# A change to a kernel

A Trainium2 kernel in raw Bass. Each change is traced through the code before it is run; then its result is given, and at the end why.

## The inputs

From the reference program:

~~~python
D_MODEL = 1024
BATCH = 1
SEQ = 256
DEPTH = 2
GRID_W = 64
CTX_LEN = 256
N_MIXERS = 2
N_POOL_LAYERS = (DEPTH + 1) // 2
N_DELTA_LAYERS = DEPTH // 2
NORM_EPS = 1e-6
POOL_WINDOWS = (2, 4, 8, 16)
N_POOL_GROUPS = 4
POOL_GROUP = D_MODEL // N_POOL_GROUPS
DN_HEADS = 8
DN_HEAD_DIM = D_MODEL // DN_HEADS
DN_CONV = 5
DN_CHUNK = 64
PEER_HEADS = 8
PEER_KEY_DIM = 256
PEER_N_KEYS = 128
PEER_N_EXPERTS = PEER_N_KEYS ** 2
PEER_TOPK = 16
PEER_BLOCK = 128
kernel_name = "hybrid_pool_deltanet_peer_dit"
_drawn_inputs = setup_inputs
def setup_inputs(seed: int = 0) -> dict:
    key = jax.random.key(seed)
    ks = jax.random.split(key, 24)
    D = D_MODEL
    f32 = jnp.float32
    nrm = lambda k, shape, s: jax.random.normal(k, shape, f32) * s
    dt = jnp.exp(jax.random.uniform(ks[13], (N_DELTA_LAYERS, 2, DN_HEADS), f32,
                                    minval=float(np.log(1e-3)), maxval=float(np.log(1e-1))))
    return {
        "x": nrm(ks[0], (BATCH, SEQ, D), 1.0),
        "c": nrm(ks[1], (BATCH, D), 1.0),
        "ctx": nrm(ks[2], (BATCH, CTX_LEN, D), 1.0),
        "c_ctx": nrm(ks[3], (D,), 1.0),
        "mod_w": nrm(ks[4], (DEPTH, D, 6 * D), 0.5 * D ** -0.5),
        "mod_b": nrm(ks[5], (DEPTH, 6 * D), 0.02),
        "norm1_g": 1.0 + nrm(ks[6], (DEPTH, D), 0.02),
        "norm2_g": 1.0 + nrm(ks[7], (DEPTH, D), 0.02),
        "pool_w": nrm(ks[8], (N_POOL_LAYERS, N_POOL_GROUPS, POOL_GROUP, POOL_GROUP), POOL_GROUP ** -0.5),
        "pool_scale": 1.0 + nrm(ks[9], (N_POOL_LAYERS, D), 0.1),
        "dn_w_in": nrm(ks[10], (N_DELTA_LAYERS, D, 4 * D + 4 * DN_HEADS), D ** -0.5),
        "dn_conv_w": nrm(ks[11], (N_DELTA_LAYERS, DN_CONV, 3 * D), DN_CONV ** -0.5),
        "dn_a_log": jnp.log(jax.random.uniform(ks[12], (N_DELTA_LAYERS, 2, DN_HEADS), f32, minval=1.0, maxval=16.0)),
        "dn_dt_bias": dt + jnp.log(-jnp.expm1(-dt)),
        "dn_norm_g": 1.0 + nrm(ks[14], (N_DELTA_LAYERS, DN_HEAD_DIM), 0.02),
        "dn_w_out": nrm(ks[15], (N_DELTA_LAYERS, D, D), D ** -0.5),
        "peer_wq": nrm(ks[16], (DEPTH, D, PEER_HEADS * PEER_KEY_DIM), D ** -0.5),
        "peer_keys": nrm(ks[17], (DEPTH, PEER_HEADS, 2, PEER_N_KEYS, PEER_KEY_DIM // 2), (PEER_KEY_DIM // 2) ** -0.5),
        "peer_u": nrm(ks[18], (DEPTH, PEER_N_EXPERTS, D), D ** -0.5),
        "peer_v": nrm(ks[19], (DEPTH, PEER_N_EXPERTS, D), 0.5),
        "final_g": 1.0 + nrm(ks[20], (D,), 0.02),
    }
def setup_inputs(seed=0):
    import zlib
    import numpy as np
    out = dict(_drawn_inputs(seed))
    spreads = {}
    factors = {'ctx': 3.055,
     'c_ctx': 4.378,
     'norm1_g': 4.146,
     'norm2_g': 3.287,
     'dn_norm_g': 8.0,
     'final_g': 2.952}
    for name, (base, spread) in spreads.items():
        noise = np.random.default_rng([zlib.crc32(name.encode()), seed]).standard_normal(out[name].shape)
        drawn = base * np.exp(spread * noise) if base else spread * noise
        out[name] = __import__('jax').numpy.asarray(drawn.astype(out[name].dtype))
    for name, factor in factors.items():
        out[name] = (out[name] * factor).astype(out[name].dtype)
    return out
~~~

## The kernel

This version passes the check below. Parts that the changes do not touch are left out, as marked.

~~~python
from contextlib import ExitStack
import numpy as np
import concourse.bass as bass
import concourse.mybir as mybir
F32 = mybir.dt.float32
F32R = mybir.dt.float32r
BF16 = mybir.dt.bfloat16
U32 = mybir.dt.uint32
ACT = mybir.ActivationFunctionType
ALU = mybir.AluOpType
AX = mybir.AxisListType
P = 128
D = 1024
NC = D // P
T = 256
# ... lines 16 to 20 left out
HEADS = 8
TOPK = 16
NKEYS = 128
# ... lines 24 to 33 left out
OCTET, QUAD = 8, 4
# ... lines 35 to 50 left out
def build(nc, a, out):
    ctx = ExitStack()
    with ctx:
        def sb(name, shape, dt=F32):
            return ctx.enter_context(nc.sbuf_tensor(name, shape, dt))
        def sem(name):
            return ctx.enter_context(nc.semaphore(name))
        buf = sb("buf", [P, NE, T])
        h_hi = sb("h_hi", [P, NC, T], F32R)
# ... lines 60 to 68 left out
        ident = sb("ident", [P, P])
        iota = sb("iota", [P, P])
        cols = sb("cols", [P, 5])
        eps, one, eps_q, inv_d, w_q = (cols[:, i:i + 1] for i in range(5))
# ... lines 73 to 81 left out
        def region(block, shape, dt=F32):
            n = int(np.prod(shape))
            if dt == BF16:
                n //= 2
            v = flat[:, block * T:block * T + n]
            if dt != F32:
                v = v.bitcast(dt)
            names = "abc"[:len(shape)]
            if len(shape) > 1:
                v = v.rearrange(f"p ({' '.join(names)}) -> p {' '.join(names)}",
                                **{c: s for c, s in zip(names[1:], shape[1:])})
            return v
# ... lines 94 to 113 left out
        c_parts = h_hi[:, 0, 0:4 * NC].rearrange("p (c b) -> p c b", b=4)
# ... lines 115 to 118 left out
        norm_std = [std, region(111, (T,)), std, region(57, (T,))]
        conv_x = region(8, (3 * HEADS, T))
        zs = region(32, (HEADS, T))
        conv_c = region(40, (2 * HEADS, T))
        cw = at(20512, 5, 3 * HEADS)
        w_ab = at(20640, NC, 4 * HEADS)
        ab_c = at(20896, 3, 4 * HEADS)
# ... lines 126 to 132 stand in the diff
        KT = at(16384, 2, HEADS, P)
        VT = at(18432, 2, HEADS, P)
        BE = at(21504, NV, CH)
        EE = at(22528, NV, 2, CH)
        X = at(24576, NV, CH)
        UM = at(25600, 2, HEADS, P)
        WT = at(27648, 2, 2, HEADS, CH)
        KG = at(29696, 2, HEADS, P)
        DA = at(31744, NV, CH)
        DC = X
        AE = {2: [g4[d][:, :, :].rearrange("p b t -> p (b t)").rearrange("p (a b) -> p a b", a=HEADS) for d in range(2)],
              3: [DA[:, HEADS * d:HEADS * d + HEADS, :] for d in range(2)]}
        QG = {2: at(12288, 2, 2, HEADS, CH), 3: at(6144, 2, 2, HEADS, CH)}
        bt = at(20480, 2, HEADS)
        ident_b = at(20640, CH).bitcast(BF16)
        amask_b = at(20704, 2 * P).bitcast(BF16)[:, 0:4 * CH].rearrange("p (a b) -> p a b", a=4)
        ctab = at(20832, 2, HEADS)
        logs = at(21120, 4, HEADS)
        tab = at(21248, 2, 2, 4, HEADS)
        ex = at(21376, 2, 2, 4, HEADS)
# ... lines 153 to 161 stand in the diff
        def full_mask(i):
            return masks[:, P * i:P * (i + 1)]
        def chunk_mask(i, n=1):
            o = 5 * P + CH * i
# ... lines 166 to 171 stand in the diff
        keys = region(80, (NQ, NKEYS))
        rt = region(88, (1024,))
        top_idx = region(93, (16, 3 * TOPK))
        top = [region(92, (16, TOPK))] + [top_idx[:, :, q * TOPK:(q + 1) * TOPK] for q in (2, 0, 1)]
        qT = region(96, (NQ, T))
        ytok = region(8, (NT, D))
        sq_c = region(16, (NC, T))
# ... lines 179 to 184 left out
        pY = ctx.enter_context(nc.psum_tensor("pY", [P, 4, 512], F32))
        pS_pair = ctx.enter_context(nc.psum_tensor("pS", [P, 2, 512], F32))
        pG_pair = ctx.enter_context(nc.psum_tensor("pG", [P, 2, 512], F32))
        pS = [pS_pair[:, i] for i in range(2)]
        pG = [pG_pair[:, i] for i in range(2)]
        banks = [pS[0], pS[1], pG[0], pG[1]]
        def by_head(bank):
            return bank.rearrange("p (h i) -> p h i", h=HEADS)
        ones_mean = inv_d[:, :].to_broadcast([P, P])
        q_weight = w_q[:, :].to_broadcast([P, P])
# ... lines 195 to 230 left out
        h_hi_ready = sem("h_hi_ready")
# ... lines 232 to 316 left out
        kg = sem("kg")
# ... lines 318 to 324 left out
        u_mm = sem("u_mm")
        u_sb = sem("u_sb")
        ws_mm = sem("ws_mm")
        vn = sem("vn")
        ds_mm = sem("ds_mm")
        s_upd = sem("s_upd")
# ... lines 331 to 339 stand in the diff
        KD = 2 * L0
        NKV = 2 * HEADS
        K2 = KD + NKV + NIN + NC
        E2 = 2 * (NQ + NE)
        E3 = E2 + NKV + NIN + NC
        class Chain:
# ... lines 346 to 352 left out
            def link(self, ins):
                self.mark(ins)
                self.wait()
            def mark(self, ins):
                self.n += 1
                ins.then_inc(self.s, 1)
# ... lines 359 to 361 left out
        def _(sp):
# ... lines 363 to 368 left out
            sp.dma_start(ident[:, :], a["ident"]).then_inc(ident_in, 16)
# ... lines 370 to 414 left out
        def _(act):
            s = nc.scalar
            tables = [0]
            def preload(func):
                s.activation(table[:, tables[0] % 10:tables[0] % 10 + 1], eps[:, :], func)
                tables[0] += 1
# ... lines 421 to 423 left out
            def norm(k, x, wait):
                wait()
                s.activation(norm_sq[k] if k < 4 else sq_c if k == 4 else sq, x, ACT.Square).then_inc(squares, 1)
                if k not in (3, 4, 5):
                    norm_root(k)
            def norm_root(k):
# ... lines 430 to 432 left out
                s.activation(norm_std[k] if k < 4 else std_c if k == 4 else std, pG[1 if k < 3 else 0][:, 0:T], ACT.Sqrt,
                             bias=eps[:, :]).then_inc(std_ready, 1)
            def split_hi(n, k0, j):
# ... lines 436 to 440 left out
                s.copy(hi[slot][:, :, :], raw[slot][:, :, :]).then_inc(hi_ready, 1)
            def h_high(src):
                for q in range(2):
                    s.copy(h_hi[:, 4 * q:4 * q + 4, :], src[:, 4 * q:4 * q + 4, :]).then_inc(h_hi_ready, 1)
            def peer(g, k0, e0, last):
                preload(ACT.Gelu)
                def q_blocks(b0, nb):
                    with act.Fori(0, nb // RING) as n:
                        for j in range(RING):
                            split_hi(n, k0 + b0, j + AHEAD)
                            act.wait_ge(block_done, RING * n + (k0 + b0 + j + 1 + RING))
                            s.copy(qT[:, bass.ds(RING * n + (b0 + j), 1), :], pS[j % 2][:, 0:T].unsqueeze(1)).then_inc(evacuated, 1)
# ... lines 453 to 464 left out
                def u_blocks(b0, nb):
                    with act.Fori(0, nb // RING) as n:
                        for j in range(RING):
                            split_hi(n, k0 + NQ + b0, j + AHEAD)
                            act.wait_ge(block_done, RING * n + (k0 + NQ + b0 + j + 1 + RING))
                            s.activation(buf[:, bass.ds(RING * n + (b0 + j), 1), :], pS[j % 2][:, 0:T].unsqueeze(1), ACT.Gelu).then_inc(evacuated, 1)
# ... lines 471 to 473 left out
                s.activation(top[0], top[0], ACT.Exp).then_inc(exp_done, 1)
                preload(ACT.Gelu)
                u_blocks(U_ROUTE, NE - RING - U_ROUTE)
                def gate_rows(n, o):
                    act.wait_ge(first_ready, 2 * n + (N_OCT * g + o + 1) if n is not None else N_OCT * g + o + 1)
                    for t in range(OCTET - ACT_GATED, OCTET):
                        tok = 16 * n + (8 * o + t) if n is not None else 8 * o + t
# ... lines 481 to 483 left out
                def gate_rows_at(n, o):
                    act.wait_ge(first_ready, OCTET * n + (N_OCT * g + o + 1))
                    for t in range(OCTET - ACT_GATED, OCTET):
                        for q in range(3):
                            i = s.activation(hots[o % 2][:, 1 + q, t, :], first_rows[:, o % 2, t, :], ACT.Copy,
                                             scale=picks[q][:, bass.ds(OCTET * OCTET * n + (OCTET * o + t), 1)])
                    i.then_inc(rows_gated, 1)
                def mod_row(n, i, h):
# ... lines 492 to 495 left out
                    s.copy(row_g, pY[0:2, i % 2, h * T:(h + 1) * T]).then_inc(row_ready, 1)
                act.wait_ge(parts_ready, g + 1)
                for j in range(RING):
# ... lines 499 to 501 left out
                    s.activation(buf[:, b, :], pS[j % 2][:, 0:T], ACT.Gelu).then_inc(evacuated, 1)
# ... lines 503 to 526 left out
                def v_body(n, b0, peel):
                    for j in range(RING):
                        b = RING * n + (b0 + j) if n is not None else b0 + j
                        act.wait_ge(block_done, b + (kv + 1))
                        s.copy(w_h(j), buf[:, bass.ds(b, 1), :] if n is not None else buf[:, b:b + 1, :]).then_inc(w_hi, 1)
# ... lines 532 to 539 left out
                s.copy(ytok[:, 0, :], pY[:, 0:2, :].rearrange("p a b -> p (a b)")).then_inc(y_tok, 1)
# ... lines 541 to 545 left out
            def mod_parts(*groups):
                for c in (RING * m + j for m in groups for j in range(RING)):
# ... lines 548 to 550 left out
                    s.copy(hi[c % RING][:, :, :].rearrange("p c e -> p (c e)"), mod_slot(c % MOD_RING).rearrange("p c e -> p (c e)")).then_inc(mod_hi, 1)
            def mod_rows(*groups):
                for m in groups:
                    act.wait_ge(mod_done, m * RING + RING + MOD_RING)
                    s.copy(row[m % 2], pS[m % 2][0:4, :]).then_inc(row_ready, 1)
            def to_sbuf(k, *groups):
                for w in groups:
                    act.wait_ge(z_mm, 4 * k + w + 1)
                    s.copy(z_tok[1 - k][:, w].rearrange("p r c -> p (r c)"), pY[:, w, :]).then_inc(z_sb, 1)
            act.wait_ge(silu_done, 1)
            cs = small[:, 128:128 + 2 * NC].rearrange("p (c b) -> p c b", b=2)
            s.copy(c_parts[:, :, 0:2], cs).then_inc(c_hi, 1)
# ... lines 563 to 565 left out
            s.activation(norm_sq[0], res[1], ACT.Square).then_inc(squares, 1)
# ... lines 567 to 574 left out
            s.activation(norm_sq[1], res[0], ACT.Square).then_inc(squares, 1)
# ... lines 576 to 596 left out
            for f in range(2):
                to_sbuf(1, 2 * f, 2 * f + 1)
                act.wait_ge(chunks_ready, 4 + 2 * f + 2)
                s.copy(h_hi[:, 4 * f:4 * f + 4, :], nrm[:, 4 * f:4 * f + 4, :]).then_inc(h_hi_ready, 1)
# ... lines 601 to 611 left out
            def conv_blocks(k0, e0, w0, dst, nb, after=(None, None)):
                def centre(n, i):
                    for j in range(RING):
# ... lines 615 to 617 left out
                        s.activation(dst[:, bass.ds(RING * n + (RING * i + j), 1), :], pY[:, j, 0:T].unsqueeze(1), ACT.Copy,
                                     scale=cw[:, 2, bass.ds(RING * n + (w0 + RING * i + j), 1)]).then_inc(tap_first, 1)
# ... lines 620 to 633 left out
            def to_z(n, j):
                s.activation(zs[:, bass.ds(RING * n + j, 1), :], pS[j % 2][:, 0:T].unsqueeze(1), ACT.Silu).then_inc(evacuated, 1)
# ... lines 636 to 643 left out
            s.activation(k_sq[0], conv_c[:, 0:HEADS], ACT.Square).then_inc(l2_sq, 1)
            def decay_logs():
                act.wait_ge(gl_x, 1)
                s.activation(ab_c[:, 2], ab_c[:, 2], ACT.Exp).then_inc(gl_e, 1)
                s.activation(gtmp, gtmp, ACT.Exp).then_inc(gl_e, 1)
                act.wait_ge(gl_e, 2)
                s.activation(gtmp, gtmp, ACT.Ln, bias=one[:, :]).then_inc(gl_e, 1)
            conv_blocks(KD + NKV, E2 + NKV, 0, conv_x, 3 * HEADS, (decay_logs, lambda: None))
            s.activation(k_sq[1], conv_x[:, HEADS:2 * HEADS], ACT.Square).then_inc(l2_sq, 1)
# ... lines 653 to 655 left out
            s.activation(logs, pG[1][:, P:P + 32].rearrange("p (a h) -> p a h", a=4), ACT.Ln, bias=eps[:, :], scale=float(D)).then_inc(logs_in, 1)
            preload(ACT.Exp)
            act.wait_ge(tabs_built, 1)
            s.activation(beta, lb_b, ACT.Exp).then_inc(beta_in, 1)
            def prepare(b, ph):
                if b % 2 == 0:
                    if b:
                        act.wait_ge(kg, b)
                    for t in range(2):
                        act.wait_ge(trans_mm, b + t + 1)
                        s.copy(KT[:, t], pY[:, 0:2, :].rearrange("p a (h i) -> p (a h) i", i=P)).then_inc(kt_sb, 1)
                act.wait_ge(tabs, b + 1)
                s.activation(ex[:, b % 2], tab[:, b % 2], ACT.Exp).then_inc(ex_ready, 1)
                act.wait_ge(be1, b + 1)
                for d in range(2):
                    x = BE[:, HEADS * d:HEADS * d + HEADS, :]
                    s.activation(x, x, ACT.Exp).then_inc(be2, 1)
                if ph:
                    act.wait_ge(ae1, b - 1)
                    for d in range(2):
                        s.activation(AE[b][d], AE[b][d], ACT.Exp).then_inc(ae2, 1)
                    act.wait_ge(qb_mm, 2 * (b - 2) + 1)
                    s.activation(QG[b][:, 0], pY[:, 0:2, :].rearrange("p c (h i) -> p c h i", i=CH), ACT.Exp).then_inc(er, 1)
                act.wait_ge(et_mm, b + 1)
                for d in range(2):
                    s.copy(EE[:, HEADS * d:HEADS * d + HEADS, 1, :], by_head(pG[d])).then_inc(et_sb, 1)
                if ph:
                    act.wait_ge(qb_mm, 2 * (b - 2) + 2)
                    s.activation(QG[b][:, 1], pY[:, 2:4, :].rearrange("p c (h i) -> p c h i", i=CH), ACT.Exp).then_inc(er, 1)
            def levels(b):
                for lv in range(4):
                    for gi, (d, q) in enumerate(GROUPS):
                        act.wait_ge(e_mm, 20 * b + 4 * lv + gi + 1)
                        g = HEADS * d + 4 * q
                        s.copy(EE[:, g:g + 4].rearrange("p v a i -> p (v a i)"), pY[:, gi, :]).then_inc(e_sb, 1)
                for q in range(2):
                    act.wait_ge(w_mm, 2 * b + q + 1)
                    for cc in range(2):
                        i = s.copy(WT[:, cc, :, 4 * q:4 * q + 4, :], pY[:, 2 * q + cc, :].rearrange("p (d h i) -> p d h i", d=2, h=4))
                    i.then_inc(wt_sb, 1)
            for b, (ph, tiles) in enumerate(BODIES):
                prepare(b, ph)
                levels(b)
            act.wait_ge(u_mm, 8)
# ... lines 700 to 724 stand in the diff
                split_hi(None, KD + NKV + NIN, j + AHEAD)
                if j:
                    act.wait_ge(y_res, j)
                    square(j - 1, j)
            act.wait_ge(y_res, NC)
            square(NC - 1, NC)
            norm_root(6)
            for f in range(2):
                act.wait_ge(normed, 6 + f + 1)
                for c in range(4 * f, 4 * f + 4):
                    i = s.activation(h_hi[:, c, :], nrm[:, c, :], ACT.Identity, bias=mods[:, 1, 3 * NC + c, 0:1])
                i.then_inc(h_hi_ready, 1)
# ... lines 737 to 742 left out
        def _(ve):
# ... lines 744 to 747 left out
            v.memset(inv_d[:, :], 1.0 / D).then_inc(ready, 1)
            v.memset(mark[:, 13:14], 0.0).then_inc(lo_ready, RING)
            def mods_add(L, c0, c1, cols):
                v.tensor_tensor(mods[:, L, c0:c1], cols.rearrange("p (a b) -> p a b", b=2),
                                small[:, L * NMOD + c0:L * NMOD + c1].unsqueeze(2).to_broadcast([P, c1 - c0, 2]),
                                ALU.add).then_inc(mod_ready, 1)
            def mods_scale(L, sub):
                scale = mods[:, L, (3 * sub + 1) * NC:(3 * sub + 2) * NC]
                g = small[:, 96 + (2 * L + sub) * NC:96 + (2 * L + sub + 1) * NC]
                link(v.scalar_tensor_tensor(scale, scale, 1.0, g.unsqueeze(2).to_broadcast([P, NC, 2]), ALU.add, ALU.mult))
# ... lines 758 to 761 left out
            def front_root(k, x):
                ve.wait_ge(std_ready, k + 1)
                link(v.reciprocal(norm_inv[k], norm_std[k]))
                link(v.tensor_tensor(norm_hn[k], x, norm_inv[k].unsqueeze(1).to_broadcast([P, NC, T]), ALU.mult))
# ... lines 766 to 773 left out
            def norm_x(part):
# ... lines 775 to 779 left out
                else:
                    for c in (2 * part - 4, 2 * part - 3):
                        ins = v.tensor_scalar(norm_out[3][:, c, :], norm_hn[3][:, c, :], mods[:, 0, 4 * NC + c, 0:1], mods[:, 0, 3 * NC + c, 0:1],
                                              ALU.mult, ALU.add)
                    if part == 5:
                        ins.then_inc(normed, 1)
            def norm_ctx(part):
# ... lines 787 to 791 left out
                else:
                    for c in (2 * part - 4, 2 * part - 3):
                        ins = v.tensor_scalar(nrm_c[:, c, :], hn_c[:, c, :], mods[:, 1, NC + c, 1:2], mods[:, 1, c, 1:2], ALU.mult, ALU.add)
                    if part == 5:
                        ins.then_inc(normed, 1)
            def norm(k, x, layer, sub, which):
# ... lines 798 to 800 left out
                for c in range(NC):
                    ins = v.tensor_scalar(nrm[:, c, :], hn[:, c, :], mods[:, layer, (3 * sub + 1) * NC + c, which:which + 1],
                                          mods[:, layer, 3 * sub * NC + c, which:which + 1], ALU.mult, ALU.add)
                ins.then_inc(normed, 1)
# ... lines 805 to 828 left out
            v.tensor_tensor(both_parts, ident[0:4, 0:2], ident[0:4, 2:4], ALU.add).then_inc(c_lo, 1)
# ... lines 830 to 860 left out
            def route_unit(u, n, part):
# ... lines 862 to 868 left out
                half = lambda x, hf: x[:, hf * NKEYS:(hf + 1) * NKEYS]
# ... lines 870 to 899 left out
            def peer(g, k0, e0, last):
# ... lines 901 to 960 left out
                def first_row(n, o):
                    tok = 16 * n + 8 * o if n is not None else 8 * o
                    v.tensor_tensor(spread(first_rows[:, o % 2], OCTET), octet_cols(), per_token(i1p, tok, OCTET), ALU.is_equal).then_inc(first_ready, 1)
                def gate_hots(n, o):
                    tok = 16 * n + 8 * o if n is not None else 8 * o
# ... lines 966 to 1011 left out
                def v_body(n, b0, peel):
                    for j in range(RING):
                        b = RING * n + (b0 + j) if n is not None else b0 + j
                        ve.wait_ge(w_hi, b + (NE * g + 1))
                        v.tensor_tensor(h_lo[:, j:j + 1, :], buf[:, bass.ds(b, 1), :] if n is not None else buf[:, b:b + 1, :],
                                        h_hi[:, j:j + 1, :].bitcast(F32), ALU.subtract).then_inc(w_lo, 1)
# ... lines 1018 to 1029 left out
            def post_steps():
# ... lines 1031 to 1039 left out
                def softmax_in(g):
                    link(v.tensor_copy(g16, val[:, :, 0]))
                    v.tensor_tensor(val, val, g16.unsqueeze(2).to_broadcast([P, 16, TOPK]), ALU.subtract).then_inc(exp_in, 1)
# ... lines 1043 to 1079 left out
            def h_low(k, src):
                for q in range(2):
                    c = slice(4 * q, 4 * q + 4)
                    ve.wait_ge(h_hi_ready, 2 * k + q + 1)
                    ins = v.tensor_tensor(h_lo[:, c, :], src[:, c, :], h_hi[:, c, :].bitcast(F32), ALU.subtract)
                ins.then_inc(h_split, 1)
# ... lines 1086 to 1100 left out
            def conv_section(c0, w0, dst, nb):
                with ve.Fori(0, nb // RING) as n:
                    ch.loop(n, RING * 3)
                    for j in range(RING):
                        ve.wait_ge(tap_first, RING * n + (c0 + j + 1))
                        for i in (0, 1, 3, 4):
                            t0, t1 = max(0, 2 - i), min(T, T + 2 - i)
                            o = dst[:, bass.ds(RING * n + j, 1), t0:t1].rearrange("p o t -> p (o t)")
                            ins = v.scalar_tensor_tensor(o, pY[:, j, t0 + i - 2:t1 + i - 2], cw[:, i, bass.ds(RING * n + (w0 + j), 1)],
# ... lines 1110 to 1112 left out
                        ins.then_inc(evacuated, 1)
# ... lines 1114 to 1123 left out
            rows = lambda i: ab_c[:, i:i + 1, :].to_broadcast([P, 4, 4 * HEADS])
            link(v.tensor_tensor(glog, pG[1][:, 0:P].rearrange("p (a b) -> p a b", a=4), rows(0), ALU.mult))
            link(v.tensor_tensor(glog, glog, rows(1), ALU.add))
# ... lines 1127 to 1129 left out
            v.tensor_copy(ident_b, ident[:, :])
# ... lines 1131 to 1133 left out
            link(v.tensor_tensor(glog, glog, gtmp, ALU.add))
# ... lines 1135 to 1143 left out
            v.memset(state[0], 0.0)
            v.memset(state[1], 0.0).then_inc(s_upd, 1)
# ... lines 1146 to 1152 left out
            v.tensor_tensor(lbr, lb_b, lr_b, ALU.add).then_inc(tabs_built, 1)
# ... lines 1154 to 1156 left out
            def spread_rows(dst, col, signal):
                for d in range(2):
                    i = v.tensor_tensor(dst[:, HEADS * d:HEADS * d + HEADS, :], eye.to_broadcast([P, HEADS, CH]),
                                        col[:, d].unsqueeze(2).to_broadcast([P, HEADS, CH]), ALU.mult)
                i.then_inc(signal, 1)
            def of_dir(x, d):
                return x[:, HEADS * d:HEADS * d + HEADS, :]
            def scan_vn(b, st, q):
                n = 4 * b + 2 * st + q
                ve.wait_ge(ws_mm, n + 1)
                x = UM[:, st, 4 * q:4 * q + 4, :]
# ... lines 1168 to 1187 stand in the diff
                tb = tab[:, b % 2]
                ve.wait_ge(small_mm, b + 1)
                if b > 1:
                    ve.wait_ge(ex_ready, b - 1)
                if b:
                    ve.wait_ge(be1, b)
# ... lines 1194 to 1197 left out
                v.tensor_tensor(tb[:, :, 0], sm[:, :, 0], lbr[:, b], ALU.add)
                v.tensor_copy(tb[:, :, 2:4], sm[:, :, 2:4])
                if ph:
# ... lines 1201 to 1206 left out
                if scan:
                    scan_vn(b - 1, 0, 0)
                    scan_vn(b - 1, 0, 1)
# ... lines 1210 to 1213 left out
                if scan:
                    scan_update(b - 1, 0, 0)
# ... lines 1216 to 1218 left out
                for d in range(2):
                    i = v.tensor_tensor(of_dir(BE, d), by_head(pY[:, d]), bt[:, d].unsqueeze(2).to_broadcast([P, HEADS, CH]), ALU.subtract)
                i.then_inc(be1, 1)
                if scan:
                    scan_update(b - 1, 0, 1)
# ... lines 1224 to 1228 left out
                link(v.tensor_tensor(BE, BE, eye.to_broadcast([P, NV, CH]), ALU.add))
# ... lines 1230 to 1232 left out
                if scan:
                    scan_vn(b - 1, 1, 0)
                    scan_vn(b - 1, 1, 1)
                if ph:
                    ve.wait_ge(w_mm, 2 * b)
                    spread_rows(DC, ctab, diag2)
                if scan:
                    scan_update(b - 1, 1, 0)
                if ph:
                    ve.wait_ge(arg2_mm, b - 1)
                    for d in range(2):
                        i = v.tensor_tensor(AE[b][d], by_head(pY[:, d]), bt[:, d].unsqueeze(2).to_broadcast([P, HEADS, CH]), ALU.subtract)
                    i.then_inc(ae1, 1)
                if scan:
                    scan_update(b - 1, 1, 1)
                if ph:
                    ve.wait_ge(kq_mm, b - 1)
                    for d in range(2):
                        ve.wait_ge(ae2, 2 * (b - 2) + d + 1)
                        i = v.tensor_tensor(AE[b][d], by_head(pY[:, 2 + d]), AE[b][d], ALU.mult)
                    i.then_inc(att, 1)
            def levels(b, ph):
                four = lambda bank: bank[:, 0:T].rearrange("p (h i) -> p h i", h=4)
                if ph:
                    ve.wait_ge(qb_mm, 2 * (b - 2) + 2)
                for lv in range(5):
                    for gi, (d, q) in enumerate(GROUPS):
# ... lines 1260 to 1263 left out
                        v.tensor_tensor(X[:, g:g + 4, :], four(banks[gi]), chunk_mask(C_LEV + 2 * lv + d).to_broadcast([P, 4, CH]), ALU.mult).then_inc(x_ready, 1)
                ve.wait_ge(ex_ready, b + 1)
                ve.wait_ge(beta_in, 1)
                for gi, (d, q) in enumerate(GROUPS):
                    g = HEADS * d + 4 * q
                    ve.wait_ge(e_mm, 20 * b + 16 + gi + 1)
                    per_row = lambda x: x[:, 4 * q:4 * q + 4].unsqueeze(2).to_broadcast([P, 4, CH])
                    v.tensor_tensor(X[:, g:g + 4, :], four(pY[:, gi]), per_row(ex[:, b % 2, d, 0]), ALU.mult)
                    v.tensor_tensor(BE[:, g:g + 4, :], four(pY[:, gi]), per_row(beta[:, b, d]), ALU.mult).then_inc(ew, 1)
                for q in range(2):
                    ve.wait_ge(u_mm, 2 * b + q + 1)
                    for st in range(2):
# ... lines 1276 to 1300 stand in the diff
                return v.tensor_scalar(hn[:, c, :], res[0][:, c, :], mods[:, 1, 4 * NC + c, 0:1], None, ALU.mult)
            for j in range(NC):
                split_lo(None, KD + NKV + NIN, j + AHEAD)
                ve.wait_ge(block_done, KD + NKV + NIN + j + 1 + RING)
                x = res[0][:, j, :]
                v.scalar_tensor_tensor(x, pS[j % 2][:, 0:T], gate1[:, j:j + 1], x, ALU.mult, ALU.add).then_inc(evacuated, 1)
# ... lines 1307 to 1312 left out
            link(v.reciprocal(inv_std, std))
            for f in range(2):
                c = slice(4 * f, 4 * f + 4)
                v.tensor_tensor(nrm[:, c, :], hn[:, c, :], inv_std.unsqueeze(1).to_broadcast([P, 4, T]), ALU.mult).then_inc(normed, 1)
            for f in range(2):
                ve.wait_ge(h_hi_ready, 2 * 5 + f + 1)
                for c in range(4 * f, 4 * f + 4):
                    ins = v.scalar_tensor_tensor(h_lo[:, c, :], nrm[:, c, :], mods[:, 1, 3 * NC + c, 0:1], h_hi[:, c, :].bitcast(F32),
                                                 ALU.add, ALU.subtract)
            ins.then_inc(h_split, 1)
            peer(2, K2, E3, True)
            ve.wait_ge(res_in, 48)
            for q in range(4):
                ve.wait_ge(y_chan, 3 + q)
                for c in (2 * q, 2 * q + 1):
                    i = v.scalar_tensor_tensor(res[0][:, c, :], y_chunk(c), mods[:, 1, 5 * NC + c, 0:1], res[0][:, c, :], ALU.mult, ALU.add)
                i.then_inc(fin_ready, 1)
            ve.wait_ge(fin_ready, 6)
            link(v.tensor_tensor(hn, res[0], fin_g2[:, :].unsqueeze(2).to_broadcast([P, NC, T]), ALU.mult))
            ve.wait_ge(std_ready, 8)
            link(v.reciprocal(inv_std, std))
            for f in range(2):
                c = slice(4 * f, 4 * f + 4)
                v.tensor_tensor(nrm[:, c, :], hn[:, c, :], inv_std.unsqueeze(1).to_broadcast([P, 4, T]), ALU.mult).then_inc(normed, 1)
        @block.gpsimd
        def _(pool):
# ... lines 1339 to 1378 left out
            for b, (ph, tiles) in enumerate(BODIES):
# ... lines 1380 to 1386 left out
                pool.wait_ge(kt_sb, 2 * (ph + 1))
# ... lines 1388 to 1392 left out
                i.then_inc(kg, 1)
# ... lines 1394 to 1401 left out
        def _(pe):
            t_ = nc.tensor
# ... lines 1404 to 1406 left out
            t_.matmul(pS[0][:, 0:2], ones_mean, inv_d[:, :].to_broadcast([P, 2]), start=True, stop=True).then_inc(mod_done, MOD_RING)
# ... lines 1408 to 1477 left out
            t_.matmul(pS[0][:, 0:2], ones_mean, inv_d[:, :].to_broadcast([P, 2]), start=True, stop=True).then_inc(block_done, RING)
            t_.matmul(pS[0][:, 0:2], ones_mean, inv_d[:, :].to_broadcast([P, 2]), start=True, stop=True).then_inc(evacuated, 2)
# ... lines 1480 to 1497 left out
            def peer(g, k0, e0, last):
# ... lines 1499 to 1593 left out
                def v_block(n, b0, j, first, lastb):
# ... lines 1595 to 1597 left out
                    for r in range(NT):
# ... lines 1599 to 1603 left out
                        for s_ in range(2):
                            mm = t_.matmul(pY[:, 2 * r + s_, :], w2, rows_of(hi[slot], s_), start=False, stop=lastb, skip_group_check=True)
# ... lines 1606 to 1612 left out
                for c in range(NC):
                    for r in range(NT):
                        bank = (pS, pG)[c // 4][c // 2 % 2] if g == 1 else pY[:, c // 2]
                        mm = t_.transpose(bank[:, (c % 2) * T + r * P:(c % 2) * T + (r + 1) * P],
                                          ytok[:, r, c * P:(c + 1) * P], ident[:, :])
# ... lines 1618 to 1624 left out
            def ab_project(k):
                for r in range(NT):
                    for c in range(NC):
                        mm = t_.matmul(pG[1][:, (2 * k + r) * 32:(2 * k + r + 1) * 32], (nrm if k else h_ctx)[:, c, r * P:(r + 1) * P], w_ab[:, c, :],
# ... lines 1629 to 1640 left out
            s_blocks(KD + NKV + 3 * HEADS, E2 + NKV + 3 * HEADS, RING)
            pe.wait_ge(l2_sq, 2)
            for i in range(4):
                for h in range(HEADS):
                    mm = t_.matmul(pG[1][:, P + HEADS * i + h:P + HEADS * i + h + 1], k_sq[i // 2][:, h, (i % 2) * P:(i % 2 + 1) * P], inv_d[:, :],
                                   start=True, stop=True, skip_group_check=True)
            mm.then_inc(l2_mm, 1)
# ... lines 1648 to 1655 stand in the diff
            def scan_ws(b, st, q):
                n = 4 * b + 2 * st + q
                pe.wait_ge(wt_sb, 2 * b + 2)
                pe.wait_ge(u_sb, 2 * b + 2)
                pe.wait_ge(s_upd, max(1, n))
                for hh in range(4):
                    for d in range(2):
                        cc, r = half(st, d)
                        mm = mm1(pS[q][r, P * hh:P * hh + P], WT[:, cc, d, 4 * q + hh, :], state[d][:, 4 * q + hh, :])
                mm.then_inc(ws_mm, 1)
            def scan_ds(b, st, q):
                n = 4 * b + 2 * st + q
                ph, tiles = BODIES[b]
                pe.wait_ge(vn, n + 1)
                pe.wait_ge(s_upd, n + 1)
                pe.wait_ge(kg, b + 1)
# ... lines 1672 to 1687 stand in the diff
                        h = 4 * q + hh
                        mm = mm1(pG[d][:, P * hh:P * hh + P], KG[r, d, h, :], UM[r, st, h, :])
                mm.then_inc(ds_mm, 1)
            def inner(b, d):
                ph, tiles = BODIES[b]
                kx = conv_x[:, HEADS:2 * HEADS] if ph else conv_c[:, 0:HEADS]
                t0 = tiles[d] * P
                return kx, [slice(t0 + CH * cc, t0 + CH * cc + CH) for cc in range(2)]
            def prepare(b, ph, tiles):
# ... lines 1697 to 1699 left out
                for d in range(2):
                    g_ = glog[:, tiles[d] + 2 * ph, 16 * d:16 * d + 8]
                    for k, m in enumerate((M_CUM + d, M_CHUNK, M_SEG, M_SEG + 1)):
                        o = 32 * d + 8 * k
                        mm = mm1(pY[:, 0, o:o + 8], full_mask(m), g_)
# ... lines 1705 to 1708 left out
                if b % 2 == 0:
                    kx, vx = (conv_x[:, HEADS:2 * HEADS], conv_x[:, 2 * HEADS:]) if ph else (conv_c[:, 0:HEADS], conv_c[:, HEADS:])
                    pe.wait_ge(tabs, b + 1)
                    for t in range(2):
# ... lines 1713 to 1715 left out
                        for h in range(HEADS):
                            t_.transpose(pY[:, h // 4, P * (h % 4):P * (h % 4) + P], kx[:, h, t * P:(t + 1) * P], ident[:, :])
                            mm = t_.transpose(pY[:, 2 + h // 4, P * (h % 4):P * (h % 4) + P], vx[:, h, t * P:(t + 1) * P], ident[:, :])
                        mm.then_inc(trans_mm, 1)
                pe.wait_ge(kt_sb, 2 * ph + 2)
                pe.wait_ge(vt_sb, 2 * ph + 2)
                for d in range(2):
                    kx, cols = inner(b, d)
                    for h in range(HEADS):
                        for cc, r in enumerate(HALVES):
                            mm = mm1(pY[r, 2 + d, CH * h:CH * h + CH], kx[:, h, cols[cc]], kx[:, h, cols[cc]])
# ... lines 1727 to 1766 left out
                if scan:
                    pe.wait_ge(s_upd, 4 * b + 1)
# ... lines 1769 to 1776 left out
            def levels(b, ph, tiles):
                pe.wait_ge(et_sb, 2 * b + 2)
                for lv in range(5):
                    for gi, (d, q) in enumerate(GROUPS):
# ... lines 1781 to 1783 left out
                        for hh in range(4):
                            for r in HALVES:
                                mm = mm1(banks[gi][r, CH * hh:CH * hh + CH], BE[r, g + hh, :], EE[r, g + hh, 1, :])
                        mm.then_inc(rp, 1)
                    if lv == 0 and ph:
                        pe.wait_ge(er, 2 * (b - 1))
                    for gi, (d, q) in enumerate(GROUPS):
                        g = HEADS * d + 4 * q
                        pe.wait_ge(x_ready, 20 * b + 4 * lv + gi + 1)
                        for hh in range(4):
                            for r in HALVES:
                                o = P * hh if lv < 4 else CH * hh
                                mm = mm1(pY[r, gi, o:o + CH], X[r, g + hh, :], EE[r, g + hh, 0, :])
                            if lv < 4:
                                for r in HALVES:
                                    mm = mm1(pY[r, gi, P * hh + CH:P * hh + P], EE[r, g + hh, 0, :], X[r, g + hh, :])
                        mm.then_inc(e_mm, 1)
                for q in range(2):
                    pe.wait_ge(ew, 4 * b + 2 * q + 2)
                    for d in range(2):
                        for hh in range(4):
                            for cc, r in enumerate(HALVES):
                                o = T * d + CH * hh
                                mm = mm1(pY[:, 2 * q + cc, o:o + CH], KT[r, tiles[d], 4 * q + hh, :], X[r, HEADS * d + 4 * q + hh, :])
                    mm.then_inc(w_mm, 1)
                    for d in range(2):
                        for hh in range(4):
                            for st in range(2):
                                _, r = half(st, d)
                                mm = mm1(banks[2 * q + st][r, P * hh:P * hh + P], BE[r, HEADS * d + 4 * q + hh, :], VT[r, tiles[d], 4 * q + hh, :])
# ... lines 1814 to 1816 left out
            for b, (ph, tiles) in enumerate(BODIES):
                prepare(b, ph, tiles)
                levels(b, ph, tiles)
            pe.wait_ge(wt_sb, 8)
            for st in range(2):
                for q in range(2):
                    scan_ws(3, st, q)
                for q in range(2):
# ... lines 1825 to 1843 stand in the diff
                return t_.matmul(pG[0][:, 0:T], ones_mean, sq[:, c, :], start=(c == 0), stop=(c == NC - 1), skip_group_check=True)
            for j in range(NC):
                s_block(None, KD + NKV + NIN, E3 - NC, j, pS[j % 2][:, 0:T], 2)
                if j >= 2:
                    square_sum(6 + j - 1, j - 2)
            for c in (NC - 2, NC - 1):
# ... lines 1850 to 1883 left out
def kernel(**x):
# ... lines 1885 to 1891 left out
    bias = np.stack([x["dn_dt_bias"][0], np.zeros((2, HEADS), np.float32)], 1).reshape(-1)
# ... lines 1893 to 1922 left out
~~~

## The check

Each version is built for the chip and then run in the instruction-level simulator with its race detector on. The run must end, and the outputs must be finite and agree with the reference within bounds. A version can fail by a data race, a semaphore race, a deadlock, NaN or inf, wrong values, a read of memory that it has not written, or a refusal by the build. The simulator fills memory that was never written with NaN and refuses most reads of bytes that still belong to an earlier tile.

## Change 1, to the kernel above

~~~diff
--- before.py
+++ after.py
@@ -126,7 +126,8 @@
         glog = at(20992, 4, 4 * HEADS)
         gtmp = at(21120, 4, 4 * HEADS)
         out_g = at(20500, 1)
-        o_acc = region(40, (HEADS, T))
+        o_tok = region(40, (2, HEADS, P))
+        o_ch = region(48, (HEADS, T))
         CH = P // 2
         NV = 2 * HEADS
         state = [at(14336 + 1024 * d, HEADS, P) for d in range(2)]
@@ -153,9 +154,10 @@
         tables = gT[:, :].rearrange("p (k b d h) -> p k b d h", k=4, b=4, d=2)
         lr_b, lb_b, lbr, beta = (tables[:, k] for k in range(4))
         k_sq = [region(84, (HEADS, T)), region(92, (HEADS, T))]
-        o_sqs = KT.rearrange("p a h t -> p (a h t)").rearrange("p (h t) -> p h t", h=HEADS)
+        o_sqs = KT
         q_sq = VT.rearrange("p a h t -> p (a h t)").rearrange("p (h t) -> p h t", h=HEADS)
-        o_inv = EE.rearrange("p v a i -> p (v a i)").rearrange("p (h t) -> p h t", h=HEADS)
+        o_stats = EE.rearrange("p v a i -> p (v a i)")[:, 0:5 * 2 * HEADS].rearrange("p (k s h) -> p k s h", k=5, s=2)
+        o_sum, q_sum, o_var, o_root, o_inv = (o_stats[:, k] for k in range(5))
         masks = gated1[:, :, :].rearrange("p a b -> p (a b)")
         M_CUM, M_CHUNK, M_SEG = 0, 2, 3
         C_EYE, C_STRICT, C_INCL, C_E0, C_LEV = 0, 1, 3, 5, 7
@@ -166,6 +168,11 @@
             return masks[:, o:o + CH * n].rearrange("p (a b) -> p a b", a=n)
         BODIES = [(b // 2, (b % 2, 1 - b % 2)) for b in range(4)]
         GROUPS = [(0, 0), (1, 0), (0, 1), (1, 1)]
+        def slot_of(b, st):
+            return (b + st) % 2
+        def slot_tokens(s, i):
+            t0 = P * s if i == 0 else P * (1 - s) + CH
+            return slice(t0, t0 + CH)
         def half(st, d):
             cc = st if d == 0 else 1 - st
             return cc, slice(CH * cc, CH * cc + CH)
@@ -331,9 +338,12 @@
         o_done = sem("o_done")
         q_sq_in = sem("q_sq_in")
         o_sq = sem("o_sq")
-        o_mm = sem("o_mm")
-        o_ln = sem("o_ln")
+        q_mm = sem("q_mm")
+        o_added = sem("o_added")
+        o_var_in = sem("o_var_in")
         o_std = sem("o_std")
+        o_scaled = sem("o_scaled")
+        o_T = sem("o_T")
         o_norm = sem("o_norm")
         y_res = sem("y_res")
         block = ctx.enter_context(nc.Block())
@@ -700,25 +710,31 @@
             s.activation(q_sq, conv_x[:, 0:HEADS], ACT.Square).then_inc(q_sq_in, 1)
             preload(ACT.Silu)
             kz = NKV + 3 * HEADS + RING
+            def o_square(st, q):
+                act.wait_ge(o_added, 2 * st + q + 1)
+                s_ = slot_of(3, st)
+                s.activation(o_sqs[:, s_, 4 * q:4 * q + 4], o_tok[:, s_, 4 * q:4 * q + 4], ACT.Square).then_inc(o_sq, 1)
+            def o_roots(st, q):
+                act.wait_ge(o_var_in, 2 * st + q + 1)
+                s_ = slot_of(3, st)
+                s.activation(o_root[:, s_, 4 * q:4 * q + 4], o_var[:, s_, 4 * q:4 * q + 4], ACT.Sqrt, bias=eps_q[:, :], scale=float(NC)).then_inc(o_std, 1)
             for j in range(RING):
                 split_hi(None, KD + kz, j + AHEAD)
                 act.wait_ge(block_done, KD + kz + j + 1 + RING)
                 s.activation(zs[:, RING + j:RING + j + 1, :], pY[:, 3, 0:T].unsqueeze(1), ACT.Silu).then_inc(evacuated, 1)
-            preload(ACT.Ln)
-            act.wait_ge(kg, 4)
-            for f in range(2):
-                act.wait_ge(s_upd, 1 + 15 + f)
-                s.activation(o_sqs[:, 4 * f:4 * f + 4], o_acc[:, 4 * f:4 * f + 4], ACT.Square).then_inc(o_sq, 1)
-            for f in range(2):
-                act.wait_ge(o_mm, f + 1)
-                s.activation(o_inv[:, 4 * f:4 * f + 4].rearrange("p h t -> p (h t)"), pY[:, 2 * f:2 * f + 2, :].rearrange("p a b -> p (a b)"),
-                             ACT.Ln, bias=eps_q[:, :], scale=float(NC)).then_inc(o_ln, 1)
-            act.wait_ge(o_ln, 2)
-            for f in range(2):
-                s.activation(o_inv[:, 4 * f:4 * f + 4], o_inv[:, 4 * f:4 * f + 4], ACT.Exp, scale=-0.5).then_inc(o_std, 1)
+                if j == 1:
+                    act.wait_ge(kg, 4)
+                    o_square(0, 0)
+                    o_square(0, 1)
+            preload(ACT.Sqrt)
+            o_roots(0, 0)
+            o_roots(0, 1)
+            for q in range(2):
+                o_square(1, q)
+                o_roots(1, q)
             for f in range(2):
                 act.wait_ge(o_norm, f + 1)
-                s.copy(h_hi[:, 4 * f:4 * f + 4, :], o_acc[:, 4 * f:4 * f + 4, :]).then_inc(h_hi_ready, 1)
+                s.copy(h_hi[:, 4 * f:4 * f + 4, :], o_ch[:, 4 * f:4 * f + 4, :]).then_inc(h_hi_ready, 1)
             def square(c0, c1):
                 s.activation(sq[:, c0:c1, :], res[0][:, c0:c1, :], ACT.Square).then_inc(squares, 1)
             for j in range(NC):
@@ -1168,20 +1184,49 @@
                 v.tensor_tensor(x, x, pS[q].rearrange("p (h t) -> p h t", h=4), ALU.subtract).then_inc(vn, 1)
             def scan_update(b, st, q):
                 n = 4 * b + 2 * st + q
-                ph, tiles = BODIES[b]
                 ve.wait_ge(ds_mm, n + 1)
                 ve.wait_ge(ex_ready, b + 1)
+                if BODIES[b][0]:
+                    add_output(b, st, q)
                 for d in range(2):
                     cc, _ = half(st, d)
-                    if ph:
-                        c0 = tiles[d] * P + CH * cc
-                        o = o_acc[:, 4 * q:4 * q + 4, c0:c0 + CH]
-                        v.tensor_tensor(o, o, pS[q][:, T * d:T * d + T].rearrange("p (h i) -> p h i", h=4), ALU.add)
                     for hh in range(4):
                         h = 4 * q + hh
                         i = v.scalar_tensor_tensor(state[d][:, h, :], state[d][:, h, :], ex[:, b % 2, d, 2 + cc, h:h + 1],
                                                    pG[d][:, P * hh:P * hh + P], ALU.mult, ALU.add)
                 i.then_inc(s_upd, 1)
+            def add_output(b, st, q):
+                ve.wait_ge(o_done, 4 * (b - 2) + 2 * st + q + 1)
+                x, y = o_tok[:, slot_of(b, st), 4 * q:4 * q + 4], pS[q].rearrange("p (h e) -> p h e", h=4)
+                if b == 2:
+                    v.tensor_copy(x, y)
+                else:
+                    v.tensor_tensor(x, x, y, ALU.add).then_inc(o_added, 1)
+            def output_stats(st, q):
+                s_ = slot_of(3, st)
+                c = slice(4 * q, 4 * q + 4)
+                ve.wait_ge(o_sq, 2 * st + q + 1)
+                link(v.tensor_reduce(o_sum[:, s_, c], o_sqs[:, s_, c], AX.X, ALU.add))
+                v.scalar_tensor_tensor(o_var[:, s_, c], o_sum[:, s_, c], inv_d[:, 0:1], q_sum[:, s_, c], ALU.mult, ALU.add).then_inc(o_var_in, 1)
+            def output_scaled(st, q):
+                s_ = slot_of(3, st)
+                c = slice(4 * q, 4 * q + 4)
+                ve.wait_ge(o_std, 2 * st + q + 1)
+                link(v.reciprocal(o_inv[:, s_, c], o_root[:, s_, c]))
+                x = o_tok[:, s_, c]
+                v.tensor_tensor(x, x, o_inv[:, s_, c].unsqueeze(2).to_broadcast([P, 4, P]), ALU.mult).then_inc(o_scaled, 1)
+            def output_gated(st, q):
+                s_ = slot_of(3, st)
+                c = slice(4 * q, 4 * q + 4)
+                ve.wait_ge(o_T, 2 * st + q + 1)
+                y = pY[:, 2 * st + q, :].rearrange("p (h t) -> p h t", h=4)
+                for i in range(2):
+                    tok = slot_tokens(s_, i)
+                    ins = v.scalar_tensor_tensor(o_ch[:, c, tok], y[:, :, CH * i:CH * i + CH], out_g[:, 0:1], zs[:, c, tok], ALU.mult, ALU.mult)
+                if st:
+                    ins.then_inc(o_norm, 1)
+                else:
+                    link(ins)
             def prepare(b, ph):
                 scan = b > 0
                 sm = pY[:, 0, 0:64].rearrange("p (d k h) -> p d k h", d=2, k=4)
@@ -1276,25 +1321,32 @@
                         i = v.tensor_copy(UM[:, st, 4 * q:4 * q + 4, :], banks[2 * q + st].rearrange("p (h t) -> p h t", h=4))
                     i.then_inc(u_sb, 1)
             for b, (ph, tiles) in enumerate(BODIES):
-                if b == 3:
-                    link(v.memset(o_acc, 0.0))
                 prepare(b, ph)
                 levels(b, ph)
-            for st in range(2):
-                for q in range(2):
-                    scan_vn(3, st, q)
-                for q in range(2):
-                    scan_update(3, st, q)
+            for q in range(2):
+                scan_vn(3, 0, q)
+            ve.wait_ge(q_mm, 1)
+            link(v.tensor_copy(q_sum, pY[:, 0, 0:2 * HEADS].rearrange("p (s h) -> p s h", s=2)))
+            for q in range(2):
+                scan_update(3, 0, q)
+            for q in range(2):
+                scan_vn(3, 1, q)
+            output_stats(0, 0)
+            output_stats(0, 1)
+            add_output(3, 1, 0)
+            output_scaled(0, 0)
+            output_scaled(0, 1)
+            output_stats(1, 0)
+            add_output(3, 1, 1)
+            output_scaled(1, 0)
             ve.wait_ge(evacuated, E3 + 2 - NC)
-            for f in range(2):
-                ve.wait_ge(o_sq, f + 1)
-                x = o_acc[:, 4 * f:4 * f + 4]
-                link(v.scalar_tensor_tensor(x, x, out_g[:, 0:1], zs[:, 4 * f:4 * f + 4], ALU.mult, ALU.mult))
-            for f in range(2):
-                ve.wait_ge(o_std, f + 1)
-                x = o_acc[:, 4 * f:4 * f + 4]
-                v.tensor_tensor(x, x, o_inv[:, 4 * f:4 * f + 4], ALU.mult).then_inc(o_norm, 1)
-            h_low(4, o_acc)
+            output_gated(0, 0)
+            output_stats(1, 1)
+            output_gated(0, 1)
+            output_scaled(1, 1)
+            output_gated(1, 0)
+            output_gated(1, 1)
+            h_low(4, o_ch)
             ve.wait_ge(lo_ready, KD + NKV + NIN + AHEAD + RING)
             def scaled(c):
                 ve.wait_ge(y_res, c + 1)
@@ -1648,8 +1700,18 @@
             def late_z(j):
                 k = NKV + 3 * HEADS + RING
                 s_block(None, KD + k, E2 + k, j, pY[:, 3, 0:T], 1)
-            def query_sums(k):
-                mm1(pY[:, k, :], q_weight, q_sq[:, 2 * k:2 * k + 2, :].rearrange("p a b -> p (a b)"), stop=False)
+            def query_sums():
+                for h in range(HEADS):
+                    for s_ in range(2):
+                        for i, r in enumerate(HALVES):
+                            mm = mm1(pY[r, 0, HEADS * s_ + h:HEADS * s_ + h + 1], q_sq[:, h, slot_tokens(s_, i)], w_q[:, :])
+                mm.then_inc(q_mm, 1)
+            def output_channels(st, q):
+                s_ = slot_of(3, st)
+                pe.wait_ge(o_scaled, 2 * st + q + 1)
+                for hh in range(4):
+                    mm = t_.transpose(pY[:, 2 * st + q, P * hh:P * hh + P], o_tok[:, s_, 4 * q + hh, :], ident[:, :])
+                mm.then_inc(o_T, 1)
             def mm1(o, l, x, start=True, stop=True):
                 return t_.matmul(o, l, x, start=start, stop=stop, skip_group_check=True)
             HALVES = [slice(0, CH), slice(CH, P)]
@@ -1672,16 +1734,17 @@
                 if ph:
                     pe.wait_ge(att, b - 1)
                     pe.wait_ge(qg, 2 * (b - 1))
-                    for d in range(2):
-                        cc, r = half(st, d)
-                        for hh in range(4):
-                            h = 4 * q + hh
-                            o = pS[q][:, T * d + CH * hh:T * d + CH * hh + CH]
-                            mm1(o, state[d][:, h, :], QG[b][:, d, cc, h, :], stop=False)
-                            mm = mm1(o, UM[r, st, h, :], AE[b][d][r, h, :], start=False)
-                        mm.then_inc(o_done, 1)
-                        if d == 0:
-                            pe.wait_ge(o_done, 2 * (n - 8) + 1)
+                    for hh in range(4):
+                        for d in range(2):
+                            cc, r = half(st, d)
+                            mm1(pS[q][r, P * hh:P * hh + P], QG[b][:, d, cc, 4 * q + hh, :], state[d][:, 4 * q + hh, :], stop=False)
+                    for hh in range(4):
+                        for d in range(2):
+                            _, r = half(st, d)
+                            mm = mm1(pS[q][r, P * hh:P * hh + P], AE[b][d][r, 4 * q + hh, :], UM[r, st, 4 * q + hh, :], start=False)
+                    mm.then_inc(o_done, 1)
+                    if n == 14 or n == 15:
+                        return
                 for hh in range(4):
                     for d in range(2):
                         _, r = half(st, d)
@@ -1825,19 +1888,14 @@
                     late_z(2 * st + q)
                     if st == 0 and q == 0:
                         pe.wait_ge(q_sq_in, 1)
-                        query_sums(0)
-                    elif st == 0:
-                        query_sums(1)
-                    elif q == 0:
-                        query_sums(2)
+                        query_sums()
                     scan_ds(3, st, q)
+                if st:
+                    output_channels(0, 0)
+                    output_channels(0, 1)
             pe.wait_ge(evacuated, E3 + 2 - NC)
-            query_sums(3)
-            for f in range(2):
-                pe.wait_ge(o_sq, f + 1)
-                for k in (2 * f, 2 * f + 1):
-                    mm = mm1(pY[:, k, :], ones_mean, o_sqs[:, 2 * k:2 * k + 2, :].rearrange("p a b -> p (a b)"), start=False)
-                mm.then_inc(o_mm, 1)
+            output_channels(1, 0)
+            output_channels(1, 1)
             pe.wait_ge(h_split, 5)
             def square_sum(count, c):
                 pe.wait_ge(squares, count)
~~~

### Trace

1. Hunks in order.
 - Layout: `o_acc` goes. `o_tok = region(40, (2, HEADS, P))` and `o_ch = region(48, (HEADS, T))` come in.
 - `o_sqs = KT`. `o_stats` takes 80 columns of EE, split into five [P, 2, 8] tables.
 - Helpers `slot_of` and `slot_tokens`.
 - Semaphores: `o_mm`, `o_ln` out; `q_mm`, `o_added`, `o_var_in`, `o_scaled`, `o_T` in.
 - ACT: squares and roots per (st, q); the waits on `s_upd` 16 and 17 go.
 - DVE functions: `scan_update` calls `add_output`; `output_stats`, `output_scaled`, `output_gated` are new.
 - DVE main: the `o_acc` memset goes; the last scan calls `scan_update(3, 0, q)` but only `add_output(3, 1, q)`.
 - PE helpers: `query_sums` writes pY bank 0 and `output_channels` transposes into pY.
 - PE `scan_ds`: output matmuls are token-major in `pS[q]`, in two passes, with a return for n = 14, 15.
 - PE tail: one `query_sums`, then four `output_channels`.

2. Layout. `region(40)` starts at 40·256 = 10240; `o_tok` is 2·8·128 = 2048 words, ending at 12288. `o_ch` covers 12288 to 14336, and state begins at 14336. Does `o_ch` hit live data? `QG[2]` is at 12288, 2048 words, the same range. Its last PE reader is `scan_ds(2, 1, 1)`, n = 11, and `o_ch` is first written in `output_gated(0, 0)`, after the waits on `ds_mm` for n = 12. `QG[3]` is at 6144 to 8192, clear of `zs` at 8192 to 10240. `conv_c` (10240 to 14336) serves bodies 0 and 1; `o_tok` is first written by `add_output(2, 0, 0)`, which runs in body 3. No live overlap is visible.

3. Slot mapping. Body 2 has tiles (0, 1). At st = 0, d = 0 takes cc = 0 of tile 0, tokens 0..63, on partitions 0..63; d = 1 takes cc = 1 of tile 1, tokens 192..255, on partitions 64..127. `slot_tokens(0, 0)` is 0..63 and `slot_tokens(0, 1)` is 128·1+64 = 192..255. Body 3 has tiles (1, 0); at st = 1 its slot is (3+1)%2 = 0, where d = 0 gives tokens 192..255 on the upper half and d = 1 gives 0..63 on the lower. These match. Body 2 fills both slots by `tensor_copy`, so the removed memset is not missed.

4. Scratch. `o_sqs` overwrites KT. PE reads KT before `w_mm`, and ACT has passed `act.wait_ge(u_mm, 8)`; pool's KG work is covered by `act.wait_ge(kg, 4)` at j == 1. EE's last readers are the level matmuls, finished before `q_mm`, and `q_sum` is written only after `ve.wait_ge(q_mm, 1)`. The stats slices are 16 columns each, disjoint per slot and q. Both close.

5. PSUM accumulation in `scan_ds`. The first pass, for hh 0..3 and both d, issues `mm1(pS[q][r, P * hh:P * hh + P], QG..., state..., stop=False)` with `start=True` by default. The second pass issues the UM products with `start=False`. Do the partial sums survive? All four column groups of one half lie in one 2 KiB bank and the same quadrants. The Trainium skill (PSUM) states that a starting matmul clears the written bits of the whole bank over the quadrants it writes, and that a later matmul without it overwrites where the bit is clear. For r = 0..63: hh = 0 sets columns 0..127; hh = 1 clears those bits and sets 128..255; and so on. After the pass only columns 384..511 have bits set. The second pass then overwrites columns 0..383 with the UM product, losing the state product for three heads of four, and adds only for hh = 3. The old code followed each starting matmul at once by its accumulating partner. This gives finite wrong values from body 2 on, without an error of its own.

6. `pS[q]` reuse. `scan_ws(n)` writes it, `scan_vn` reads it and raises `vn`, `scan_ds(n)` waits `vn >= n + 1` and overwrites it, then `add_output` waits `o_done >= 4 * (b - 2) + 2 * st + q + 1`. For b = 2 this is 1..4 and for b = 3 it is 5..8; `scan_ds` now raises `o_done` once per call, 8 in all. Next, `scan_ws(3, 1, q)` needs `s_upd >= 14 + q`, which means update 12 + q is done. These counts agree.

7. Count of `s_upd`. `v.memset(state[1], 0.0).then_inc(s_upd, 1)` gives 1. Each `scan_update` ends with `i.then_inc(s_upd, 1)`, so after update n the value is n + 2. The old ACT waits, `1 + 15 + f` = 16 and 17, agree: update 14 gives 16 and update 15 gives 17. In the new version, bodies 1 to 3 call four updates each for b - 1 = 0..2, twelve in total (n = 0..11), so the value is 13. The tail calls `scan_update(3, 0, q)`: n = 12 gives 14, n = 13 gives 15. After that the DVE calls `add_output(3, 1, 0)` and `add_output(3, 1, 1)`, whose only increment is `.then_inc(o_added, 1)`. The final value is 15.

8. Who waits for more? `scan_ds` keeps, before its `if ph:`, the unchanged lines `pe.wait_ge(vn, n + 1)` and `pe.wait_ge(s_upd, n + 1)`. By trips:
 - n = 0 needs 1, given by the memset.
 - n = 12 needs 13, given by update 11.
 - n = 13 needs 14, given by update 12.
 - n = 14 needs 15, given by update 13, so it passes and raises `o_done` to 7.
 - n = 15 needs 16, formerly given by update 14, which no longer runs.
 Can the early return avoid it? `if n == 14 or n == 15: return` stands after the output matmuls, so after the wait. The PE tail still calls `scan_ds(3, st, q)` for st = 1, q = 1, with n = 12+2+1 = 15. PE stops there with `s_upd` at 15.

9. The rest of the cycle. DVE goes through `add_output(3, 1, 0)` (`o_done` 7), the scaled and stats steps, then waits `o_done >= 8` in `add_output(3, 1, 1)`. Only `scan_ds` n = 15 raises it to 8. PE never reaches `output_channels(0, 0)` either, so `o_T` stays 0. No DVE instruction after this point raises `s_upd`, so even letting DVE run on would not free PE. ACT waits for `o_added >= 4` in `o_square(1, 1)`. No printed line elsewhere increments `s_upd`, and the former waits of 16 and 17 fit exactly the 1 + 16 increments counted.

10. Remaining places. `q_sum` is copied from pY bank 0 before DVE scales anything, and the transposes into that bank wait for `o_scaled`; this orders them. `late_z` uses bank 3, and `output_channels(1, 1)` comes after `evacuated`. `output_scaled` reads `o_inv` after a link. `output_stats` reads one PSUM-free pair plus a [P, 1] scalar, legal operands for VectorE. The transposes' operands are F32 from SBUF into F32 PSUM. Nothing further is found.

11. Weighing. Two faults stand. The cleared written bits would give wrong finite values in three heads of four, but these show only in a comparison of outputs. The missing increment is certain on every schedule: PE needs `s_upd` 16 and the total is 15, so the run never ends and no output is compared. The forecast is a hang at `scan_ds(3, 1, 1)`, with wrong values hidden behind it.

Verdict before the run: it deadlocks (chance of passing: 2 in 100).

### Result

The version deadlocked.

~~~text
DeadlockException: Deadlock detected!
simulate(): machine quiescent with 12 timeline(s) still parked — deadlock:
  The program has branches, so an instruction said to be still to come may never run.
  Core 0: PE is stuck at I-15588 (EventSemaphore, just before kernel.py:1716): s_upd (Sem222) is 15 and must be >= 16. Everything found on this core that adds to it has run; DVE I-7360 (TensorScalarPtr, kernel.py:1195) is the last in program order.
  Core 0: SP is stuck at I-16626 (FusedRegOps, just before kernel.py:398): lo_ready (Sem105) is 598 and must be >= 599. DVE I-7422 (TensorTensor, kernel.py:873) would add 1, but comes 21 instructions after I-7388, where DVE is stuck; 65 more instructions would add to it.
  Core 0: ACT is stuck at I-3671 (Activation, kernel.py:716): o_added (Sem227) is 3 and must be >= 4. DVE I-7388 (TensorTensor, kernel.py:1204) wou
~~~

## Trying a fix

Steps 7 to 9 found the hang: PE at I-15588 needs `s_upd` 16, while update 13 leaves it at 15. Updates 14 and 15 are gone by design, so the last wait must ask for 15. Step 5's cleared written bits also need each starting matmul's partner before the next start in the same bank and quadrants.

~~~diff
--- before.py
+++ after.py
@@ -1730,5 +1730,5 @@
                 ph, tiles = BODIES[b]
                 pe.wait_ge(vn, n + 1)
-                pe.wait_ge(s_upd, n + 1)
+                pe.wait_ge(s_upd, min(n + 1, 15))
                 pe.wait_ge(kg, b + 1)
                 if ph:
@@ -1739,7 +1739,4 @@
                             cc, r = half(st, d)
                             mm1(pS[q][r, P * hh:P * hh + P], QG[b][:, d, cc, 4 * q + hh, :], state[d][:, 4 * q + hh, :], stop=False)
-                    for hh in range(4):
-                        for d in range(2):
-                            _, r = half(st, d)
                             mm = mm1(pS[q][r, P * hh:P * hh + P], AE[b][d][r, 4 * q + hh, :], UM[r, st, 4 * q + hh, :], start=False)
                     mm.then_inc(o_done, 1)
~~~

Only n = 15 changes its wait. Update 13 has then finished the state that its output reads, and `vn` 16 frees `pS[1]`; no state product follows. Each starting matmul is now completed before the next one clears the bits, and the two directions write different quadrants. `o_done` still reaches 8, which releases DVE, ACT and `output_channels`. The tail past this point has not yet run, so an ordering fault there is the remaining risk. Chance of passing: 86 in 100.

The patched version passed the check.

The run confirms that the program now ends and its outputs agree with the reference; it was not run on a chip. The patch cures both faults: `min(n + 1, 15)` waits for the last state update that still runs, and the paired matmuls keep their sums. It gives up the two separate passes over hh and d. Both hunks were run together, so neither is proven alone. No other printed place needs mending.

## Why change 1 failed

The deciding rule is that a wait above the sum of all increments never passes; it comes from the code and the message. An early return placed after such a wait does not help. Before the change, `scan_update(3, 1, 0)` supplied the increment. A chip would hang too: the Trainium skill (Debugging Trainium Hangs) names an unsatisfiable semaphore wait as a cause.

For the second fault, a starting matmul clears the bits over its bank and quadrants, so its partner has to come before the next start there.

The trace in hindsight. Steps 7, 8 and 9 decided it, and the first message confirms their counts. Step 9's claim about other increments rested partly on left-out lines; the message settles it.

Step 5's second fault agrees with the rule of the Trainium skill's PSUM page, but its wrong values were not seen, because the hang came first.

To carry over. When a change drops the last calls of a function that raises a semaphore, recount the final value and compare it with every remaining wait, including waits placed before an early return. When a PSUM accumulation loop is split in two, check that no later starting matmul in the same bank and quadrants comes between a group's start and its accumulating partner.
